# A change to a kernel

A Trainium2 kernel in Tile. Each change is traced through the code before it is run; then its result is given, and at the end why.

## The inputs

From the reference program:

~~~python
D_MODEL = 1024
BATCH = 1
SEQ = 1024
DEPTH = 2
N_MIXERS = 2
N_MLSTM_LAYERS = (DEPTH + N_MIXERS - 1) // N_MIXERS
N_ATTN_LAYERS = DEPTH // N_MIXERS
MLSTM_HEADS = 4
MLSTM_QK_DIM = D_MODEL // (2 * MLSTM_HEADS)
MLSTM_V_DIM = D_MODEL // MLSTM_HEADS
MLSTM_CHUNK = 128
MLSTM_N_GATES = 4 * MLSTM_HEADS
MLSTM_IN_WIDTH = 2 * MLSTM_HEADS * MLSTM_QK_DIM + 2 * D_MODEL + MLSTM_N_GATES
FGATE_BIAS_LO = 3.0
FGATE_BIAS_HI = 6.0
ATTN_HEAD_DIM = 64
ATTN_Q_HEADS = D_MODEL // ATTN_HEAD_DIM
ATTN_KV_HEADS = 4
ATTN_GROUP = ATTN_Q_HEADS // ATTN_KV_HEADS
WINDOW = 128
ATTN_BLOCK = 128
ATTN_IN_WIDTH = (ATTN_Q_HEADS + 2 * ATTN_KV_HEADS) * ATTN_HEAD_DIM
ROPE_THETA = 10000.0
D_FF = -(-(8 * D_MODEL) // (3 * 256)) * 256
EPS = 1e-6
kernel_name = "bidir_mlstm_swa_hybrid_trunk"
_drawn_inputs = setup_inputs
def setup_inputs(seed: int = 0) -> dict:
    key = jax.random.key(seed)
    ks = jax.random.split(key, 16)
    f32 = jnp.float32
    def w(k, shape, fan_in):
        return jax.random.normal(k, shape, f32) * (fan_in ** -0.5)
    x = jax.random.normal(ks[0], (BATCH, SEQ, D_MODEL), f32)
    positions = jnp.broadcast_to(jnp.arange(SEQ, dtype=jnp.int32), (BATCH, SEQ))
    norm_mix_w = 1.0 + 0.02 * jax.random.normal(ks[1], (DEPTH, D_MODEL), f32)
    norm_ffn_w = 1.0 + 0.02 * jax.random.normal(ks[2], (DEPTH, D_MODEL), f32)
    norm_final_w = 1.0 + 0.02 * jax.random.normal(ks[3], (D_MODEL,), f32)
    mlstm_w_in = w(ks[4], (N_MLSTM_LAYERS, D_MODEL, MLSTM_IN_WIDTH), D_MODEL)
    fbias = jnp.linspace(FGATE_BIAS_LO, FGATE_BIAS_HI, MLSTM_HEADS, dtype=f32)
    base = jnp.stack([jnp.zeros_like(fbias), fbias, jnp.zeros_like(fbias), fbias], axis=0)
    mlstm_b_gate = (base[None] + 0.1 * jax.random.normal(ks[5], (N_MLSTM_LAYERS, 4, MLSTM_HEADS), f32)
                    ).reshape(N_MLSTM_LAYERS, MLSTM_N_GATES)
    mlstm_norm_w = 1.0 + 0.02 * jax.random.normal(ks[6], (N_MLSTM_LAYERS, D_MODEL), f32)
    mlstm_w_out = w(ks[7], (N_MLSTM_LAYERS, D_MODEL, D_MODEL), D_MODEL)
    attn_w_in = w(ks[8], (N_ATTN_LAYERS, D_MODEL, ATTN_IN_WIDTH), D_MODEL)
    attn_sink = 0.5 * jax.random.normal(ks[9], (N_ATTN_LAYERS, ATTN_Q_HEADS), f32)
    attn_w_out = w(ks[10], (N_ATTN_LAYERS, ATTN_Q_HEADS * ATTN_HEAD_DIM, D_MODEL), ATTN_Q_HEADS * ATTN_HEAD_DIM)
    ffn_w_in = w(ks[11], (DEPTH, D_MODEL, 2 * D_FF), D_MODEL)
    ffn_w_out = w(ks[12], (DEPTH, D_FF, D_MODEL), D_FF)
    return {"x": x, "positions": positions, "norm_mix_w": norm_mix_w, "norm_ffn_w": norm_ffn_w,
            "norm_final_w": norm_final_w, "mlstm_w_in": mlstm_w_in, "mlstm_b_gate": mlstm_b_gate,
            "mlstm_norm_w": mlstm_norm_w, "mlstm_w_out": mlstm_w_out, "attn_w_in": attn_w_in,
            "attn_sink": attn_sink, "attn_w_out": attn_w_out, "ffn_w_in": ffn_w_in,
            "ffn_w_out": ffn_w_out}
def setup_inputs(seed=0):
    import zlib
    import numpy as np
    out = dict(_drawn_inputs(seed))
    spreads = {}
    factors = {'norm_ffn_w': 2.905,
     'norm_final_w': 8.987,
     'mlstm_norm_w': 4.691,
     'attn_sink': 64.0,
     'attn_w_in': 2.725,
     'attn_w_out': 2.731}
    for name, (base, spread) in spreads.items():
        noise = np.random.default_rng([zlib.crc32(name.encode()), seed]).standard_normal(out[name].shape)
        drawn = base * np.exp(spread * noise) if base else spread * noise
        out[name] = __import__('jax').numpy.asarray(drawn.astype(out[name].dtype))
    for name, factor in factors.items():
        out[name] = (out[name] * factor).astype(out[name].dtype)
    return out
~~~

## The kernel

This version passes the check below. Parts that the changes do not touch are left out, as marked.

~~~python
import math
from contextlib import ExitStack, contextmanager
from fractions import Fraction
import numpy as np
import concourse.bass as bass
import concourse.tile as tile
from concourse import mybir
from concourse._compat import with_exitstack
from concourse.masks import make_identity
F32 = mybir.dt.float32
F32R = mybir.dt.float32r
I32 = mybir.dt.int32
# ... lines 13 to 16 left out
P = 128
S = 1024
D = 1024
KT = D // P
HALF = 512
# ... lines 22 to 25 left out
DFF = 2816
NF = DFF // P
EPS = 1e-6
NEG = -3.0e38
SLAB = 2 * S
UNIT = 1032
N_UNITS = 46
FF_CHUNKS = ((0, 6), (6, 14), (14, 22))
# ... lines 34 to 38 left out
def _pieces(n, bits):
    rest = Fraction("6.28318530717958647692528676655900576839433879875021164194988918461563281257")
    out = []
    for _ in range(n):
# ... lines 43 to 56 left out
class Pair:
    def __init__(self, tiles):
        self.tiles = tiles
    def __getitem__(self, key):
        rows, cols = key
        a, b = cols.start or 0, cols.stop or SLAB
        i = a // S
        assert b <= (i + 1) * S, (a, b)
        return self.tiles[i][rows, a - i * S:b - i * S]
class Trunk:
    def __init__(self, ctx, tc, h):
        self.tc, self.nc, self.h = tc, tc.nc, h
        self.n = 0
        pool = lambda name, bufs: ctx.enter_context(tc.tile_pool(name=name, bufs=bufs))
        self.const = pool("const", 1)
        self.sl = pool("sl", N_UNITS)
        dram = ctx.enter_context(tc.tile_pool(name="keep", bufs=1, space=DRAM))
        self.ykeep = [dram.tile([P, SLAB], F32, name=f"ykeep{i}") for i in range(6)]
        self.hkeep = [[dram.tile([P, S], F32, name=f"hkeep{i}_{f}") for f in range(NF)] for i in range(2)]
        self.gkeep = dram.tile([4, NH, S], F32, name="gkeep")
        self.xkeep = dram.tile([P, KT, S], F32, name="xkeep")
        self.rkeep = dram.tile([4, 64, P], F32, name="rkeep")
        self.bounce = [dram.tile([4, 4, 32, S], F32, name=f"bounce{i}") for i in range(5)]
        self.pending = None
        self.cut_tiles = []
        self.tiles = self.feed(self.sources())
    def nm(self, s):
# ... lines 84 to 94 stand in the diff
    def slab(self, dtype=F32, name="slab"):
        return Pair([self.unit(dtype, name) for _ in range(2)])
    def t(self, shape, dtype, tag, bufs):
        return self.tmp.tile(shape, dtype, name=self.nm(tag), tag=tag, bufs=bufs)
    def t2(self, dtype=F32):
        return self.t([P, HALF], dtype, "t2", self.n_t2)
    def bank(self, tag):
        return self.ps.tile([P, HALF], F32, name=self.nm(tag), tag=tag, bufs=self.banks[tag])
    def setup(self):
        nc, c = self.nc, self.const
        self.nw = c.tile([P, 6, KT], F32, name="nw")
        nc.sync.dma_start(self.nw, self.h["norms"])
        next(self.tiles)
        self.ident = c.tile([P, P], F32, name="ident")
        make_identity(nc, self.ident)
        self.ones_r = c.tile([P, P], F32R, name="ones")
# ... lines 111 to 114 left out
    def sources(self):
# ... lines 116 to 123 left out
        for i in range(2):
            for f in range(NF):
                ffn[i] += cols(h["ffn_in"][i, f])
            for f0, f1 in FF_CHUNKS:
                ffn[i] += [h["ffn_out"][i, d, :, f0 * P:f1 * P] for d in range(KT)]
# ... lines 129 to 134 left out
    def feed(self, srcs):
        def load(i):
            if i >= len(srcs):
                return
            n = srcs[i].shape[-1]
            raw = self.unit(name="raw")[:, :n]
            self.nc.sync.dma_start(raw, srcs[i])
            ready.append((raw, n))
        ready = []
        load(0)
        yield
        for j in range(1, AHEAD):
            load(j)
        for i in range(len(srcs)):
            load(i + AHEAD)
            yield ready.pop(0)
    def cut(self, fast=False):
        nc = self.nc
        r, n = next(self.tiles)
        hi, lo = self.unit(F32R, "wh")[:, :n], self.unit(F32R, "wl")[:, :n]
# ... lines 155 to 160 left out
    def w(self, fast=False):
        return self.cut_tiles.pop() if self.cut_tiles else self.cut(fast=fast)
    def ahead(self):
        if not self.cut_tiles:
            self.cut_tiles.append(self.cut())
    def split(self, hi, lo, src, eng=None):
        self.nc.scalar.activation(hi, src, AF.Copy)
        (eng or self.nc.vector).tensor_tensor(lo, src, hi.bitcast(F32), op=ALU.subtract)
    def split_scaled(self, hi, lo, src, scale):
        self.nc.scalar.activation(hi, src, AF.Copy, scale=scale)
        self.nc.vector.scalar_tensor_tensor(
            lo, src, scale, hi.bitcast(F32), op0=ALU.mult, op1=ALU.subtract
        )
# ... lines 174 to 180 left out
    def product(self, pairs, done, n, rows=P, cols=HALF, bank="mm"):
        st = {}
        def part(i):
            if i == 0:
                p = pairs()
                st["ps"] = self.bank(bank)[:rows, :cols]
                st["jobs"] = three(p[:-1]) + three(p[-1:])
            jobs = st["jobs"]
            for j in range(len(jobs) * i // n, len(jobs) * (i + 1) // n):
                l, r = jobs[j]
                self.nc.tensor.matmul(st["ps"], lhsT=l, rhs=r, start=j == 0, stop=j == len(jobs) - 1)
            if i == n - 1:
                done(st["ps"])
        return [lambda i=i: part(i) for i in range(n)]
    def load_x(self, src):
        self.x = [self.unit(name="x") for _ in range(KT)]
        for half in range(2):
# ... lines 198 to 200 left out
    def keep_x(self, d):
        self.nc.scalar.dma_start(self.xkeep[:, d, :], self.x[d])
# ... lines 203 to 206 left out
    def norm_begin(self, which, kind="plain"):
        self.which = which
        self.seen = [0, 0]
        self.kind = kind
        self.R = self.const.tile([P, S], F32, name=self.nm("R"), tag="R", bufs=1)
        self.rcol = self.const.tile([P, NC], F32, name=self.nm("rcol"), tag="rcol", bufs=1)
        if kind == "plain":
            self.hn = [[None] * KT for _ in range(2)]
# ... lines 215 to 217 left out
        o = half * HALF
        return self.hn[0][k][:, o:o + HALF], self.hn[1][k][:, o:o + HALF]
    def norm_split(self, d, half):
        if half == 0:
            for i, name in enumerate(("hnh", "hnl")):
                self.hn[i][d] = self.unit(F32R, name)
        self.split_scaled(*self.hnv(d, half), self.xv(d, half), self.nw[:, self.which, d:d + 1])
    def norm_square(self, d, half):
        nc = self.nc
        x, acc = self.xv(d, half), self.Rv(half)
        n = self.seen[half]
        self.seen[half] += 1
        if n == 0:
            nc.scalar.activation(acc, x, AF.Square)
            return
        sq = self.t2()
# ... lines 234 to 239 stand in the diff
        a, b = (self.slab() for _ in range(2))
        for d in range(KT):
            x = self.xv(d, half)
            sq = (b if d % 2 else a)[:, d // 2 * HALF:(d // 2 + 1) * HALF]
            if half and d < 6:
                nc.scalar.activation(sq, x, AF.Square)
            else:
                G.tensor_tensor(sq, x, x, op=ALU.mult)
        V.tensor_tensor(a[:, :S], a[:, :S], b[:, :S], op=ALU.add)
        G.tensor_tensor(a[:, S:], a[:, S:], b[:, S:], op=ALU.add)
        yield
        V.tensor_tensor(a[:, :S], a[:, :S], a[:, S:], op=ALU.add)
        V.tensor_tensor(self.Rv(half), a[:, :HALF], a[:, HALF:S], op=ALU.add)
        yield
    def norm_add(self, d, half):
        if self.kind == "plain":
            self.norm_split(d, half)
        self.norm_square(d, half)
    def norm_forms(self, i):
        nc = self.nc
        V, A, G = nc.vector, nc.scalar, nc.gpsimd
        xa, xb = self.x[i], self.x[i + 4]
        wa, wb = (self.nw[:, self.which, d:d + 1] for d in (i, i + 4))
# ... lines 263 to 268 stand in the diff
        V.tensor_tensor(t12[:, lo_], ya[:, hi_], ya[:, lo_], op=ALU.subtract)
# ... lines 270 to 282 stand in the diff
            "t1": two(f12, lo_), "t2": two(f12, hi_), "t3": two(f34, lo_), "t4": two(f34, hi_),
        })
    def rsqrt(self, out, ss, n, tag, w):
        nc = self.nc
        v = self.t([P, w], F32, tag + "v", 2)
        g = self.t([P, w], F32, tag + "g", 2)
        nc.vector.tensor_scalar(v, ss, 1.0 / n, EPS, op0=ALU.mult, op1=ALU.add)
        nc.gpsimd.tensor_tensor(out, v, self.mhalf[:, :w], op=ALU.pow)
        for _ in range(2):
            nc.vector.scalar_tensor_tensor(g, out, -0.5, out, op0=ALU.mult, op1=ALU.mult)
            nc.vector.tensor_tensor(g, g, v, op=ALU.mult)
            nc.vector.scalar_tensor_tensor(out, g, 1.5, out, op0=ALU.add, op1=ALU.mult)
    def norm_sums(self, half):
        nc = self.nc
        pss = self.bank("mx")
        acc = self.Rv(half)
# ... lines 299 to 303 left out
    def spread(self, t, n):
        nc = self.nc
        hi, lo = (self.t2(F32R)[:, :n] for _ in range(2))
# ... lines 307 to 313 left out
        rb = self.bank("mx")[:, :n]
        nc.tensor.matmul(rb, lhsT=self.ones_r, rhs=hi, start=True, stop=False)
        nc.tensor.matmul(rb, lhsT=self.ones_r, rhs=lo, start=False, stop=True)
        nc.scalar.activation(self.R[:, t:t + n], rb, AF.Copy)
# ... lines 318 to 320 left out
    def last_add(self, d, t, n, po):
# ... lines 322 to 324 left out
        acc = self.R[:, t:t + n]
        if d == 0:
            nc.scalar.activation(acc, x, AF.Square)
            return
        sq = self.t2()[:, :n]
        nc.scalar.activation(sq, x, AF.Square)
        if d < KT - 1:
            nc.gpsimd.tensor_tensor(acc, acc, sq, op=ALU.add)
        else:
            self.sq = sq
    def last_sums(self, t, n):
        nc = self.nc
        pss = self.bank("mx")
        m, c = n // P, t // P
        for j in range(m):
            o = slice(t + j * P, t + (j + 1) * P)
            nc.tensor.matmul(pss[:, j:j + 1], lhsT=self.R[:, o], rhs=self.ones[:, 0:1], start=True, stop=False)
            nc.tensor.matmul(
                pss[:, j:j + 1], lhsT=self.sq[:, j * P:(j + 1) * P], rhs=self.ones[:, 0:1], start=False, stop=True
            )
        self.rsqrt(self.rcol[:, c:c + m], pss[:, :m], D, "n", m)
    def last_out(self, t, n):
# ... lines 347 to 349 left out
        o = [o] + [self.slab() for _ in range(KT // m - 1)]
        f = [o[k // m][:, k % m * n:(k % m + 1) * n] for k in range(KT)]
        w = [self.nw[:, self.which, k:k + 1] for k in range(KT)]
# ... lines 353 to 356 left out
        R = self.R[:, t:t + n]
        for k in range(KT):
            if k in late:
                nc.gpsimd.tensor_tensor(f[k], f[k], R, op=ALU.mult)
# ... lines 361 to 367 left out
    def settle(self):
        if self.pending:
            self.pending.pop(0)()
    def Rv(self, half):
        return self.R[:, half * HALF:(half + 1) * HALF]
    def dense_pairs(self, w, half, m=P):
        hi, lo = w
        return [((hi[:, k * m:(k + 1) * m], lo[:, k * m:(k + 1) * m]), self.hnv(k, half)) for k in range(KT)]
    def dense(self, w, half, m=P, bank="mm"):
        box = []
        for f in self.product(lambda: self.dense_pairs(w, half, m), box.append, 1, rows=m, bank=bank):
            f()
        return box[0]
    def v_parts(self, done):
        st = {}
        def part(c, j, n, i):
            if (c, j, i) == (0, 0, 0):
                st["w"] = [self.w(True), self.w(True)]
            half, o = c // 4, (c % 4) * P
            if j == 0 and i == 0:
                st[c] = self.bank("mm")[:, :DV]
            w = st["w"][j]
            pairs = []
            for k in range(4):
                x, e = self.hnv(4 * j + k, half), k * DV
                pairs.append(((x[0][:, o:o + P], x[1][:, o:o + P]), (w[0][:, e:e + DV], w[1][:, e:e + DV])))
            jobs = three(pairs)
            for a in range(len(jobs) * i // n, len(jobs) * (i + 1) // n):
                l, r = jobs[a]
                self.nc.tensor.matmul(
                    st[c], lhsT=l, rhs=r, start=j == 0 and a == 0, stop=j == 1 and a == len(jobs) - 1
                )
            if j == 1 and i == n - 1:
                done(c, st[c])
# ... lines 402 to 435 stand in the diff
            c = slice(k * P, (k + 1) * P)
            l, r = out[left], f[right]
            for a, b in ((0, 0), (0, 1), (1, 0)):
                self.nc.tensor.matmul(
# ... lines 440 to 507 stand in the diff
            if last:
                self.norm_begin(which, "final" if final else "plain")
            ahead = [] if last else list(range(*FF_CHUNKS[ci + 1]))
            def product(po, w, t, n):
                jobs = []
                for k in range(f1 - f0):
                    c = slice(k * P, (k + 1) * P)
                    jobs += three([((w[0][:, c], w[1][:, c]), tuple(h[:, t:t + n] for h in hs[f0 + k]))])
                for j, (l, r) in enumerate(jobs):
                    nc.tensor.matmul(po, lhsT=l, rhs=r, start=j == 0, stop=j == len(jobs) - 1)
            if last and final:
                ws = []
                parts = ((0, HALF), (HALF, 256), (HALF + 256, 256))
                for j, (t, n) in enumerate(parts):
                    for d in range(KT):
                        if j == 0:
                            ws.append(self.w())
                        po = self.bank("mm")[:, :n]
                        product(po, ws[d], t, n)
                        self.last_add(d, t, n, po)
                        if j and d == 0:
                            self.last_sums(*parts[j - 1])
                        if j and d == 2:
                            self.last_out(*parts[j - 1])
                self.last_sums(*parts[-1])
                self.last_out(*parts[-1])
                return
            for d in range(KT):
                w = self.w()
                for half in range(2):
                    po = self.bank("mm")
                    product(po, w, half * HALF, HALF)
                    if half == 0:
                        self.ahead()
                    x = self.xv(d, half)
                    V.tensor_tensor(x, x, po, op=ALU.add)
# ... lines 544 to 551 stand in the diff
    def out_pair(self, ys, last=False):
        nc = self.nc
        st = {}
        def piece(e, half):
            d = D_ORDER[e]
            def pairs():
                if e % 2 == 0 and half == 0:
                    st["w"] = self.w()
                if e % 2 == 1 and half == 0 and not (last and e == KT - 1):
                    self.ahead()
                w = st["w"]
                c = (e % 2) * HALF
                return [
                    (
                        (w[0][:, c + (2 * j + k) * P:c + (2 * j + k + 1) * P], w[1][:, c + (2 * j + k) * P:c + (2 * j + k + 1) * P]),
                        (y[half][:, k * HALF:(k + 1) * HALF], y[half][:, S + k * HALF:S + (k + 1) * HALF]),
                    )
                    for j, y in enumerate(ys) for k in range(2)
                ]
# ... lines 571 to 582 stand in the diff
        raw = self.slab()
        for j in range(2):
            self.nc.sync.dma_start(raw[:, j * S:(j + 1) * S], kept[:, j * S:(j + 1) * S])
        def halves():
            for half in range(2):
                t = self.slab(F32R)
                for j in range(2):
                    o = j * HALF
                    self.split(
                        t[:, o:o + HALF], t[:, S + o:S + o + HALF],
                        raw[:, j * S + half * HALF:j * S + (half + 1) * HALF], self.nc.vector if j else self.nc.gpsimd,
                    )
                y.append(t)
        return halves
    def gates(self):
        nc, h, c = self.nc, self.h, self.rows_pool
        V, A, T = nc.vector, nc.scalar, nc.tensor
        w = self.w()
        bg = c.tile([16, 1], F32, name="bg")
        A.dma_start(bg, h["bgate"])
        rows = self.rows_pool.tile([P, SLAB], F32R, name="rows")
        nc.gpsimd.memset(rows.bitcast(F32), 0.0)
        E = self.t2()[:, :P]
# ... lines 606 to 615 left out
        yield
        ps = []
        for half in range(2):
            ps.append(self.dense(w, half, 16, "pn"))
            yield
        for half in range(2):
            d = gr[:16, half * HALF:(half + 1) * HALF]
            V.tensor_tensor(d, ps[half], self.Rv(half)[:16], op=ALU.mult)
            V.tensor_scalar(d, d, bg, None, op0=ALU.add)
        A.dma_start(self.gkeep.rearrange("k h s -> (k h) s"), gr[:16, :S])
        tl = self.slab()
        gi = iter(range(16))
        tile_ = lambda: (lambda o: tl[:Q, o * P:(o + 1) * P])(next(gi))
        I, F, a, e, z, z2, p, b, M, it = (tile_() for _ in range(10))
        for dst, j in ((F, 2), (I, 0)):
            nc.sync.dma_start(dst, self.gkeep[j:j + 2].rearrange("d h (c l) -> (d h c) l", l=P))
        yield
        V.scalar_tensor_tensor(a, F, -1.0, F, op0=ALU.mult, op1=ALU.max)
        A.activation(e, a, AF.Exp, scale=-1.0)
        V.tensor_scalar(a, e, 2.0, None, op0=ALU.add)
        V.reciprocal(z2, a)
        V.tensor_tensor(z, e, z2, op=ALU.mult)
        V.tensor_tensor(z2, z, z, op=ALU.mult)
# ... lines 639 to 641 left out
        V.scalar_tensor_tensor(p, p, 1.0, z, op0=ALU.add, op1=ALU.mult)
        V.tensor_scalar(F, F, 0.0, None, op0=ALU.min)
# ... lines 644 to 660 left out
        V.tensor_tensor(am, bl, cl, op=ALU.add)
        yield
        pt = self.bank("mx")
# ... lines 664 to 677 left out
        yield
        pm = self.bank("mx")
        T.matmul(pm[:Q, 0:1], lhsT=row[:, 3 * Q:], rhs=self.ones[0:1, 0:1], start=True, stop=True)
        V.tensor_copy(mp, pm[:Q, 0:1])
        V.tensor_tensor(ml, mp, cl, op=ALU.max)
        V.tensor_scalar(nml, ml, -1.0, None, op0=ALU.mult)
        V.tensor_scalar(M, cm, mp, None, op0=ALU.max)
        rw = self.unit(F32R)[:Q, :4 * P].rearrange("p (j l) -> p j l", l=P)
        A.activation(rw[:, 0], M, AF.Copy, scale=-1.0)
        V.scalar_tensor_tensor(rw[:, 1], M, -1.0, rw[:, 0].bitcast(F32), op0=ALU.mult, op1=ALU.subtract)
        A.activation(it, M, AF.Exp, bias=mp, scale=-1.0)
        self.split(rw[:, 2], rw[:, 3], it)
        nc.sync.dma_start(self.rkeep.rearrange("j p l -> p j l"), rw.bitcast(F32))
        for j in range(2):
            for d in range(2):
                r0 = 64 * j + 32 * d
                (nc.sync if d else A).dma_start(
# ... lines 695 to 697 left out
        self.nM, self.it = rows[:, :S], rows[:, S:]
        A.activation(u[:, 1], u[:, 0], AF.Exp, bias=nml)
        V.tensor_tensor(e, b, M, op=ALU.add)
        A.activation(u[:, 2], e, AF.Exp, scale=-1.0)
        yield
        pc = self.bank("mx")
        for j in range(3):
            T.transpose(pc[:, j * Q:(j + 1) * Q], u[:, j], self.ident[:Q, :Q])
        self.col = c.tile([P, 3, Q], F32, name="col")
        V.tensor_copy(self.col.rearrange("p a b -> p (a b)"), pc[:, :3 * Q])
        sp = sm[:, 2:3]
        A.activation(sp, mp, AF.Exp, bias=nml)
        V.tensor_scalar(e[:, :Q], self.ident[:Q, :Q], sp, None, op0=ALU.mult)
        pd = self.bank("mx")
# ... lines 712 to 714 left out
    def cidx(self, c, d, hh):
        return 32 * d + hh * NC + c
    def m_in(self, hh, t):
        nc, h = self.nc, self.h
        V, A = nc.vector, nc.scalar
        st = {}
        def feature(unit, w, half):
            dst = lambda: t["qk" if unit == 0 else "so"][:, w * S + half * HALF:w * S + (half + 1) * HALF]
            def pairs():
                if w == 0 and half == 0:
                    t["qk" if unit == 0 else "so"] = self.slab()
                if half == 0:
                    st["w"] = self.w()
                else:
                    self.ahead()
                return self.dense_pairs(st["w"], half)
            def done(ps):
                if unit == 0 and w == 0:
                    V.scalar_tensor_tensor(
                        dst(), ps, 128.0 ** -0.5, self.Rv(half), op0=ALU.mult, op1=ALU.mult
                    )
                else:
                    V.tensor_tensor(dst(), ps, self.Rv(half), op=ALU.mult)
                if unit:
                    A.activation(dst(), dst(), AF.Sigmoid)
            return self.product(pairs, done, 8)
        def value(c, ps):
            if c == 0:
                t["vx"] = [[], []]
            if c % 4 == 0:
                for i, val in ((0, 1.0), (1, 0.0)):
                    vx = self.sl.tile([P, 4, VX], F32R, name=self.nm("vx"), tag="unit")
# ... lines 747 to 750 left out
            self.split_scaled(*vx, ps, self.rcol[:, c:c + 1])
        fs = sum((feature(u, w, half) for u in range(2) for w in range(2) for half in range(2)), [])
        return fs, self.v_parts(value)
    def m_mix(self, hh, st, keep):
        nc = self.nc
        V, A, G, T = nc.vector, nc.scalar, nc.gpsimd, nc.tensor
        y = []
        def scores(half):
            if half == 0:
                st["s"] = [self.slab(F32R) for _ in range(2)]
            pst = self.bank("mx")
# ... lines 762 to 768 left out
            for d in range(2):
                r = 32 * d + hh
                pm = self.bank("pk")
# ... lines 772 to 775 left out
                w = self.t2()
                for cc in range(4):
                    c = half * 4 + cc
                    A.activation(
                        w[:, cc * P:(cc + 1) * P], pm[:, cc * P:(cc + 1) * P], AF.Exp,
                        bias=self.col[:, 0, self.cidx(c, d, hh):self.cidx(c, d, hh) + 1],
# ... lines 782 to 784 left out
                G.affine_select(
# ... lines 786 to 791 left out
                self.split(t[:, o:o + HALF], t[:, S + o:S + o + HALF], w, G)
        def prep(d, j):
            half = j ^ d
            q, k = st["qk"].tiles
            r = 32 * d + hh
# ... lines 797 to 799 left out
            pi = self.bank("pn")
# ... lines 801 to 804 left out
            f = self.t2()
            V.tensor_tensor(f, q[:, half * HALF:(half + 1) * HALF], pi, op=ALU.mult)
            self.split(st["q"][:, o:o + HALF], st["q"][:, S + o:S + o + HALF], f, V)
            kt = k[:, half * HALF:(half + 1) * HALF]
            if j == 0:
                pk = self.bank("pk")
                for cc in range(4):
                    T.transpose(pk[:, cc * P:(cc + 1) * P], kt[:, cc * P:(cc + 1) * P], self.ident)
                A.activation(kt, pk, AF.Copy)
            f = self.t2()
            V.tensor_tensor(
                f.rearrange("p (c e) -> p c e", c=4), (kt if j else pk).rearrange("p (c e) -> p c e", c=4),
                self.col[:, 1, self.cidx(4 * half, d, hh):self.cidx(4 * half, d, hh) + 4].unsqueeze(2).broadcast_to([P, 4, P]), op=ALU.mult,
            )
            self.split(st["k"][:, o:o + HALF], st["k"][:, S + o:S + o + HALF], f, V)
        cp = [None, None]
        prev = [None, None]
        def part(t, d, cc):
            o = d * HALF + cc * P
            return t[:, o:o + P], t[:, S + o:S + o + P]
        def vxc(c):
            return tuple(st["vx"][i][c // 4][:, c % 4] for i in range(2))
        def state(s, d):
# ... lines 828 to 834 left out
            pk = self.bank("pk")
# ... lines 836 to 838 left out
            else:
                V.scalar_tensor_tensor(
                    cf, cf, self.sp[:, self.cidx(c, d, hh):self.cidx(c, d, hh) + 1], pk[:, :VX], op0=ALU.mult, op1=ALU.add
                )
            cp[d] = (self.t([P, VX], F32R, "cp", 6), self.t([P, VX], F32R, "cp", 6))
            self.split(*cp[d], cf, V)
        def step(s, d):
# ... lines 846 to 849 left out
            pn = self.bank("pn")
# ... lines 851 to 855 left out
            V.scalar_tensor_tensor(
                dn, pn[:, DV:DV + 1], -1.0, self.col[:, 2, self.cidx(c, d, hh):self.cidx(c, d, hh) + 1], op0=ALU.mult, op1=ALU.max
# ... lines 858 to 860 left out
            if s < 4:
                A.activation(hc, pn[:, :DV], AF.Copy, scale=dn)
            else:
# ... lines 864 to 867 left out
                A.activation(junk, hc, AF.Square, accum_out=st["ss"][:, c:c + 1])
# ... lines 869 to 871 left out
        def finish(half, dv):
# ... lines 873 to 880 left out
            pt = self.bank("pn")
# ... lines 882 to 884 left out
            f = self.t2()
            V.scalar_tensor_tensor(
                f, pt, self.nw[:, 5, 2 * hh + dv:2 * hh + dv + 1],
                so[:, dv * S + half * HALF:dv * S + (half + 1) * HALF], op0=ALU.mult, op1=ALU.mult,
            )
            if keep is None:
                o = dv * HALF
                self.split(y[half][:, o:o + HALF], y[half][:, S + o:S + o + HALF], f, G)
            else:
                nc.sync.dma_start(keep[:, dv * S + half * HALF:dv * S + (half + 1) * HALF], f)
# ... lines 895 to 905 left out
    def mlstm(self):
        nc, h = self.nc, self.h
        with ExitStack() as es:
            self.rows_pool = es.enter_context(self.tc.tile_pool(name="rows", bufs=1))
            es.enter_context(self.phase("m", 5, dict(mm=2, pn=2, pk=2, mx=2)))
# ... lines 911 to 913 left out
            next(gates)
            with self.tc.manual_schedule(engines={mybir.EngineType.Activation}):
                sums = [self.norm_direct(half) for half in range(2)]
                for half in range(2):
                    for d in range(KT):
                        self.norm_split(d, half)
                        if half and d == 4:
                            next(sums[0])
                    next(gates)
                    next(sums[half])
                next(sums[1])
            st = [{} for _ in range(NH)]
            ins = [self.m_in(hh, st[hh]) for hh in range(NH)]
            mix = [self.m_mix(hh, st[hh], self.ykeep[hh] if hh < NH - 1 else None) for hh in range(NH)]
            marks = (11, 16, 28, 36, 44)
            norms = [lambda: self.norm_sums(0), lambda: self.norm_rows(0), lambda: self.norm_sums(1), lambda: self.norm_rows(1)]
            for i, f in enumerate(ins[0][0]):
                if i in (1, 3, 4, 7):
                    norms.pop(0)()
                if i in marks:
                    next(gates, None)
# ... lines 935 to 937 left out
            for hh in range(NH):
                early, steps, late, y = mix[hh]
                if hh + 1 < NH:
                    weave(steps, ins[hh + 1][0])
                    nxt = mix[hh + 1][0]
                    both = [late[0], nxt[0], late[1], late[2], nxt[1], late[3], late[4], nxt[2], nxt[3]]
                    weave(both, ins[hh + 1][1])
                else:
                    backs = [self.take_back(self.ykeep[j], y01[j]) for j in range(2)]
                    self.load_x(h["x"])
                    back = lambda: self.take_back(self.ykeep[2], y2)()
                    idle = [lambda: None]
                    a, b = 4, 6
                    weave(steps[:a] + backs + steps[a:b])
                    weave(steps[b:] + [back] + late[:1] + 4 * idle + late[1:] + 4 * idle, self.out_pair(y01))
            self.norm_begin(1, "forms")
            weave(self.out_pair([y2, y], True))
            self.norm_end()
    def rope_tables(self):
        nc = self.nc
        V, A = nc.vector, nc.scalar
        self.cos, self.sin, ang, kh, r1, kl = (self.unit() for _ in range(6))
        invf = self.const.tile([P, 1], F32, name="invf")
        nc.sync.dma_start(invf, self.h["invf"])
# ... lines 962 to 990 stand in the diff
        st = {"late": []}
        def first(half, p1):
            t = st[half] = self.slab()
            a, b, c, d = (t[:, j * HALF:(j + 1) * HALF] for j in range(4))
            o = half * HALF
            V.tensor_tensor(a, p1, self.cos[:, o:o + HALF], op=ALU.mult)
            V.tensor_tensor(d, p1, self.sin[:, o:o + HALF], op=ALU.mult)
        def second(half, p2):
            t = st[half]
            a, b, c, d = (t[:, j * HALF:(j + 1) * HALF] for j in range(4))
            o = half * HALF
            V.tensor_tensor(b, p2, self.sin[:, o:o + HALF], op=ALU.mult)
            V.tensor_tensor(c, p2, self.cos[:, o:o + HALF], op=ALU.mult)
            G.tensor_tensor(a, a, b, op=ALU.subtract)
            G.tensor_tensor(c, c, d, op=ALU.add)
            sp = self.slab(F32R)
            for j, src in ((0, a), (1, c)):
                hi, lo = (sp[:, (j + i) * HALF:(j + i + 1) * HALF] for i in (0, 2))
                if scale is None:
                    self.split(hi, lo, src)
                else:
                    self.split_scaled(hi, lo, src, scale)
# ... lines 1013 to 1017 left out
        def dense(w, half):
            def pairs():
                if half == 0:
                    st["w"] = self.w()
                else:
                    self.ahead()
                if pre and w == 0 and half == 1:
                    self.settle()
                if pre and w == 1 and half == 0:
                    self.settle()
                    pre()
                    for i, p in enumerate(st["late"]):
                        first(i, p)
                return self.dense_pairs(st["w"], half)
            def done(ps):
                if w:
                    second(half, ps)
                elif pre:
                    st["late"].append(ps)
                else:
                    first(half, ps)
            return self.product(pairs, done, 12)
        return sum((dense(w, half) for w in range(2) for half in range(2)), [])
    def load_q(self, g):
        self.qst[g] = [self.slab(F32R) for _ in range(2)]
# ... lines 1043 to 1055 left out
    def attn_values(self):
        def value(c, ps):
            if c == 0:
                self.vt = [
                    [u.rearrange("p (c g a e) -> p c g a e", c=4, g=2, a=2) for u in self.slab(F32R).tiles]
                    for _ in range(2)
                ]
            for j in range(2):
                src = ps[:, j * P:(j + 1) * P].rearrange("p (g e) -> p g e", g=2)
                v = self.vt[j][c // 4]
                self.split_scaled(v[:, c % 4, :, 0], v[:, c % 4, :, 1], src, self.rcol[:, c:c + 1])
# ... lines 1067 to 1071 left out
    def attn_soft(self, g, b, st):
        nc = self.nc
        V, A, G, T = nc.vector, nc.scalar, nc.gpsimd, nc.tensor
# ... lines 1075 to 1077 left out
        def head(hd):
# ... lines 1079 to 1081 left out
            e, (mx, dn, ek) = st["e"], st["m"]
            qst, kk = self.qst[g], self.ks[g]
            ps = self.bank("sc")
            lq = qst[hd // 2][:, (hd % 2) * S + b * P:(hd % 2) * S + (b + 1) * P]
            for j in range(2):
                T.matmul(
                    ps[:, :n], lhsT=lq, rhs=kk[:, j * S + k0 * P:j * S + (k0 + nk) * P],
# ... lines 1089 to 1091 left out
            V.tensor_tensor_reduce(
                out=e[:, hd, :n], in0=ps[:, :n], in1=self.mask[:, m0:m0 + n], scale=1.0, scalar=self.nsink[:, s],
                op0=ALU.add, op1=ALU.min, accum_out=mx[:, c],
            )
            A.activation(e[:, hd, :n], e[:, hd, :n], AF.Exp, bias=mx[:, c], scale=-1.0, accum_out=dn[:, c])
            A.activation(ek[:, c], mx[:, c], AF.Exp, bias=self.sink[:, s])
        def scale(j):
            e, (mx, dn, ek) = st["e"], st["m"]
# ... lines 1100 to 1102 left out
            G.tensor_tensor(
# ... lines 1104 to 1106 left out
    def attn_tr(self, g, b, st):
        k0, nk = self.band(b)
        def block(t):
            pt = self.bank("tp")
            for i, hd in enumerate((0, 2, 1, 3)):
                self.nc.tensor.transpose(pt[:, i * P:(i + 1) * P], st["e"][:, hd, t * P:(t + 1) * P], self.ident)
            hi, lo = self.t2(F32R), self.t2(F32R)
            self.split(hi, lo, pt)
            st.setdefault("p", []).append((hi, lo))
        return [lambda t=t: block(t) for t in range(nk)]
    def attn_pv(self, g, b, st):
        nc = self.nc
        V, A, G = nc.vector, nc.scalar, nc.gpsimd
# ... lines 1120 to 1122 left out
        po = self.bank("mx")
# ... lines 1124 to 1127 left out
        t = self.R[:64, :HALF]
        A.activation(t, po[64:128], AF.Copy)
        o = self.R[:, HALF + b % 2 * 256:HALF + b % 2 * 256 + 256]
# ... lines 1131 to 1139 left out
        else:
# ... lines 1141 to 1144 left out
            self.split(*yy, o2, G)
    def attn_setup(self):
        nc = self.nc
        V, G = nc.vector, nc.gpsimd
        mask = self.mask = self.const.tile([P, 3 * P], F32, name="mask")
        G.memset(mask, 0.0)
        G.affine_select(
# ... lines 1152 to 1154 left out
        G.affine_select(
# ... lines 1156 to 1162 left out
    def attn(self):
# ... lines 1164 to 1169 left out
        with self.phase("a", 6, dict(mm=3, sc=2, tp=2, mx=1)):
# ... lines 1171 to 1179 left out
            st = [{} for _ in units]
# ... lines 1181 to 1185 left out
            for i in range(n + 3):
# ... lines 1187 to 1195 left out
                    j = i + 1 - NQ
                    backs.append(self.take_back(self.ykeep[3 + j], y01[j]))
                if i == NQ:
                    for f in backs:
                        f()
                    self.load_x(self.xkeep)
                if i < NQ:
                    k = len(qs) * (i + 1) // NQ
                    fill, nq = qs[nq:k], k
                else:
                    k = max(0, len(outs) * (i - NQ) // (n + 2 - NQ))
                    fill, no = outs[no:k], k
                weave([lambda m=m: [f() for f in m] for m in main], fill)
            self.norm_begin(3, "forms")
            weave(self.out_pair(self.y23, True))
            self.norm_end()
# ... lines 1212 to 1223 stand in the diff
def trunk(ctx: ExitStack, tc: tile.TileContext, h):
    Trunk(ctx, tc, h).run()
def _pack(w):
    k, n = w.shape[0] // P, w.shape[1]
    return w.reshape(k, P, n).transpose(1, 0, 2).reshape(P, k * n)
def _two(a, b):
    return np.concatenate([_pack(a), _pack(b)], axis=1)
def _pack_out(wo):
    w = wo.reshape(2, 4, P, KT, P)[:, :, :, list(D_ORDER)].reshape(2, 4, P, 2, 4, P).transpose(0, 3, 2, 4, 1, 5)
    return np.ascontiguousarray(w).reshape(4, P, 2 * D)
def arrange(inp):
    g = lambda n: np.asarray(inp[n])
    out = {}
    out["x"] = np.ascontiguousarray(g("x")[0].T.reshape(KT, P, S).transpose(1, 0, 2))
    out["pos"] = np.ascontiguousarray(g("positions").reshape(1, S))
    j = np.arange(P) % 32
# ... lines 1240 to 1253 left out
    for hh in range(NH):
        units.append(_two(w[:, hh * P:(hh + 1) * P], w[:, 512 + hh * P:512 + (hh + 1) * P]))
        o = 2048 + hh * DV
        units.append(_two(w[:, o:o + P], w[:, o + P:o + DV]))
        wv = w[:, 1024 + hh * DV:1024 + (hh + 1) * DV]
# ... lines 1259 to 1272 left out
    out["ffn_in"] = np.ascontiguousarray(
        fi.reshape(2, KT, P, 2, NF, P).transpose(0, 4, 2, 3, 1, 5)
    ).reshape(2, NF, P, 2 * D)
    out["ffn_out"] = np.ascontiguousarray(
        fo.reshape(2, NF, P, KT, P).transpose(0, 3, 2, 1, 4)
    ).reshape(2, KT, P, NF * P)
    return out
def kernel(**inputs):
# ... lines 1281 to 1289 left out
    h["out"] = nc.dram_tensor("out_0_dram", (P, KT, S), F32, kind="ExternalOutput").ap()
# ... lines 1291 to 1294 left out
    return np.ascontiguousarray(o.transpose(1, 0, 2).reshape(D, S).T).reshape(1, S, D)
~~~

## The check

Each version is built for the chip and then run in the instruction-level simulator with its race detector on. The run must end, and the outputs must be finite and agree with the reference within bounds. A version can fail by a data race, a semaphore race, a deadlock, NaN or inf, wrong values, a read of memory that it has not written, or a refusal by the build. The simulator fills memory that was never written with NaN and refuses most reads of bytes that still belong to an earlier tile. Tile gives a tile its slot at its first write; tiles of one tag take their slots in the order in which the code first writes them, while other ready work may be reordered; a deadlock over slots is found when the kernel is built. The race detector takes semaphore waits and drains, with what follows from them, as order. Queue order serves between TensorE's matmuls and transposes, except in the row-tile case below; on another engine it does not order a compute instruction's write after an earlier compute instruction's read, whatever the distance. It also counts as data races, when nothing orders them, two engines on one PSUM bank and 32-partition quadrant, reads included; two matmuls from different row tiles of one tiling mode into one bank and quadrant; and two Pool instructions in which different Q7 cores both read or both write the same 16 partitions, the cores being counted from each operand's start partition. A wait on an engine's compute instruction covers its earlier compute instructions. Most reads of SBUF or PSUM bytes last written under another tensor's name are refused, padding included.

## Change 1, to the kernel above

~~~diff
--- before.py
+++ after.py
@@ -84,11 +84,11 @@
         self.n += 1
         return f"{s}_{self.n}"
     @contextmanager
-    def phase(self, name, n_t2, banks):
+    def phase(self, name, n_t2, banks, spare=False):
         tc = self.tc
         with tc.tile_pool(name=name, bufs=2) as tmp:
             with tc.tile_pool(name=name + "p", bufs=2, space=PSUM) as ps:
-                self.tmp, self.n_t2, self.ps, self.banks = tmp, n_t2, ps, banks
+                self.tmp, self.n_t2, self.ps, self.banks, self.spare = tmp, n_t2, ps, banks, spare
                 yield
     def unit(self, dtype=F32, name="slab"):
         return self.sl.tile([P, UNIT], dtype, name=self.nm(name), tag="unit")[:, :S]
@@ -234,6 +234,15 @@
         nc.scalar.activation(sq, x, AF.Square)
         eng = nc.vector if n == KT - 1 else nc.gpsimd
         eng.tensor_tensor(acc, acc, sq, op=ALU.add)
+    def norm_square_row(self, d):
+        nc = self.nc
+        if not self.seen[0]:
+            nc.scalar.activation(self.R, self.x[d], AF.Square)
+        else:
+            sq = self.unit(name="sq")
+            nc.scalar.activation(sq, self.x[d], AF.Square)
+            nc.vector.tensor_tensor(self.R, self.R, sq, op=ALU.add)
+        self.seen = [n + 1 for n in self.seen]
     def norm_direct(self, half):
         nc = self.nc
         V, G = nc.vector, nc.gpsimd
@@ -263,6 +272,10 @@
         lo_, hi_ = slice(0, HALF), slice(HALF, S)
         f1 = self.unit(F32R, "f1")
         self.split_scaled(f1[:, lo_], f1[:, hi_], xa[:, lo_], wa)
+        pair = lambda n: (self.unit(F32R, n + "h"), self.unit(F32R, n + "l"))
+        f23 = pair("f23")
+        self.split_scaled(*f23, xb, wb)
+        f12 = pair("f12")
         ya = self.unit(name="ya")
         A.activation(ya, xa, AF.Copy, scale=wa)
         t12, t34 = self.unit(name="t12"), self.unit(name="t34")
@@ -270,13 +283,9 @@
         V.scalar_tensor_tensor(t12[:, hi_], xb[:, hi_], wb, t12[:, lo_], op0=ALU.mult, op1=ALU.subtract)
         V.scalar_tensor_tensor(t34[:, lo_], xb[:, hi_], wb, ya[:, hi_], op0=ALU.mult, op1=ALU.subtract)
         V.scalar_tensor_tensor(t34[:, hi_], xb[:, lo_], wb, t12[:, hi_], op0=ALU.mult, op1=ALU.subtract)
-        pair = lambda n: (self.unit(F32R, n + "h"), self.unit(F32R, n + "l"))
-        f12 = pair("f12")
-        self.split(*f12, t12, G)
-        f23 = pair("f23")
-        self.split_scaled(*f23, xb, wb)
+        self.split(*f12, t12)
         f34 = pair("f34")
-        self.split(*f34, t34, G)
+        self.split(*f34, t34)
         two = lambda f, c: (f[0][:, c], f[1][:, c])
         self.forms.append({
             "b11": (f1[:, lo_], f1[:, hi_]), "b21": two(f23, lo_), "b22": two(f23, hi_),
@@ -402,34 +411,35 @@
         order = [(0, 0), (1, 0), (0, 1), (1, 1)] + [(c, j) for c in range(2, NC) for j in range(2)]
         return [lambda c=c, j=j, i=i: part(c, j, 2, i) for c, j in order for i in range(2)]
     def left(self):
-        V, G = self.nc.vector, self.nc.gpsimd
+        V = self.nc.vector
         g, u = next(self.tiles)[0], next(self.tiles)[0]
         lo_, hi_ = slice(0, HALF), slice(HALF, S)
         a11, a12, a21, a22 = g[:, lo_], g[:, hi_], u[:, lo_], u[:, hi_]
-        s12, s34 = (self.t([P, S], F32, "s", 3) for _ in range(2))
+        wide = (lambda: self.t([P, S], F32, "s", 3)) if self.spare else (lambda: self.unit(name="s"))
+        s12, s34 = wide(), wide()
         pair = lambda n: (self.unit(F32R, n + "h"), self.unit(F32R, n + "l"))
         two = lambda f, c: (f[0][:, c], f[1][:, c])
         out = {}
         def one():
             wa = pair("wa")
-            self.split(*wa, g, G)
+            self.split(*wa, g)
             out["a11"], out["a12"] = two(wa, lo_), two(wa, hi_)
             V.tensor_tensor(s12[:, lo_], a21, a22, op=ALU.add)
             V.tensor_tensor(s12[:, hi_], s12[:, lo_], a11, op=ALU.subtract)
         def two_():
-            wb = pair("wb")
-            self.split(*wb, s12, G)
-            out["s1"], out["s2"] = two(wb, lo_), two(wb, hi_)
             V.tensor_tensor(s34[:, lo_], a11, a21, op=ALU.subtract)
             V.tensor_tensor(s34[:, hi_], a12, s12[:, hi_], op=ALU.subtract)
+            wc = pair("wc")
+            self.split(*wc, s34)
+            out["s3"], out["s4"] = two(wc, lo_), two(wc, hi_)
         def three_():
-            wc = pair("wc")
-            self.split(*wc, s34, G)
-            out["s3"], out["s4"] = two(wc, lo_), two(wc, hi_)
+            wb = pair("wb")
+            self.split(*wb, s12)
+            out["s1"], out["s2"] = two(wb, lo_), two(wb, hi_)
         def four():
             wd = self.unit(F32R, "wd")
             out["a22"] = (wd[:, lo_], wd[:, hi_])
-            self.split(*out["a22"], a22, G)
+            self.split(*out["a22"], a22)
         return out, [one, two_, three_, four]
     def seven(self, out, ps, left, right, start=True, stop=True):
         for k, f in enumerate(self.forms):
@@ -440,68 +450,72 @@
                     ps, lhsT=l[a][:, c], rhs=r[b], start=start and k + a + b == 0,
                     stop=stop and k == 3 and a == 1, skip_group_check=True,
                 )
-    def ffn_up(self, i, between=None):
+    def ffn_up(self, i):
         nc = self.nc
         V, A, G = nc.vector, nc.scalar, nc.gpsimd
-        cur, todo = self.left()
-        for f in todo:
-            f()
+        cur, self.first = self.first, None
+        self.hs = {}
         for f in range(NF):
-            if f == 1 and between:
-                between()
-            nxt, todo = self.left() if f + 1 < NF else (None, [])
+            if f + 1 < NF:
+                nxt, todo = self.left()
+            else:
+                nxt, todo = None, [lambda k=k: self.hidden(i, k) for k in range(FF_CHUNKS[0][1] - 2)]
             more = lambda: todo.pop(0)() if todo else None
             hs = self.unit(name="hs")
             R0, R1 = self.Rv(0), self.Rv(1)
-            pa, pb = self.bank("mm"), self.bank("mm")
+            pa = self.bank("mm")
             self.seven(cur, pa, "a11", "b11")
             p1 = self.t2()
             A.activation(p1, pa, AF.Copy)
+            pe = self.bank("mm")
+            self.seven(cur, pe, "s4", "b22")
+            more()
+            self.seven(cur, pa, "a12", "b21", start=False)
+            pb = self.bank("mm")
+            self.seven(cur, pb, "s2", "t2")
             self.settle()
-            self.seven(cur, pb, "s2", "t2")
             u2 = self.t2()
             V.tensor_tensor(u2, pb, p1, op=ALU.add)
-            more()
-            self.seven(cur, pa, "a12", "b21", start=False)
+            pc = self.bank("mm")
+            self.seven(cur, pc, "s1", "t1")
             self.settle()
+            V.tensor_tensor(u2, pc, u2, op=ALU.add)
             g0 = self.t2()
             V.tensor_tensor(g0, pa, R0, op=ALU.mult)
             A.activation(g0, g0, AF.Silu)
             G.tensor_tensor(g0, g0, R0, op=ALU.mult)
+            V.tensor_tensor(u2, pe, u2, op=ALU.add)
+            V.tensor_tensor(u2, u2, R1, op=ALU.mult)
+            A.activation(u2, u2, AF.Silu)
+            G.tensor_tensor(u2, u2, R1, op=ALU.mult)
             more()
             self.seven(cur, pb, "s3", "t3", start=False)
             u3 = self.t2()
             V.tensor_tensor(u3, pb, p1, op=ALU.add)
-            pc = self.bank("mm")
-            self.seven(cur, pc, "s1", "t1")
-            more()
             c22 = self.t2()
             V.tensor_tensor(c22, pc, u3, op=ALU.add)
+            V.tensor_tensor(hs[:, HALF:], u2, c22, op=ALU.mult)
+            more()
             pd = self.bank("mm")
             self.seven(cur, pd, "a22", "t4")
             V.tensor_tensor(u3, pd, u3, op=ALU.add)
             V.tensor_tensor(hs[:, :HALF], g0, u3, op=ALU.mult)
             more()
-            self.seven(cur, pc, "s4", "b22", start=False)
-            V.tensor_tensor(u2, pc, u2, op=ALU.add)
-            V.tensor_tensor(u2, u2, R1, op=ALU.mult)
-            A.activation(u2, u2, AF.Silu)
-            G.tensor_tensor(u2, u2, R1, op=ALU.mult)
-            V.tensor_tensor(hs[:, HALF:], u2, c22, op=ALU.mult)
             nc.scalar.dma_start(self.hkeep[i][f], hs)
             cur = nxt
-    def ffn_down(self, i, which, final=False, spill=None):
-        nc = self.nc
-        V, G = nc.vector, nc.gpsimd
-        def load(f):
-            raw = self.unit(name="hraw")
-            nc.sync.dma_start(raw, self.hkeep[i][f])
-            hl = self.unit(F32R, "hh"), self.unit(F32R, "hl")
-            self.split(*hl, raw, V if f % 2 else G)
-            return hl
-        hs = {}
-        for f in range(*FF_CHUNKS[0]):
-            hs[f] = load(f)
+    def hidden(self, i, f):
+        raw = self.unit(name="hraw")
+        self.nc.sync.dma_start(raw, self.hkeep[i][f])
+        self.hs[f] = self.unit(F32R, "hh"), self.unit(F32R, "hl")
+        self.split(*self.hs[f], raw)
+    def ffn_down(self, i, which, final=False, spill=None, side=()):
+        nc = self.nc
+        V = nc.vector
+        side = iter(side)
+        hs = self.hs
+        for f in range(len(hs), FF_CHUNKS[0][1]):
+            self.hidden(i, f)
+        self.ahead()
         self.load_x(self.xkeep)
         for ci, (f0, f1) in enumerate(FF_CHUNKS):
             last = ci == len(FF_CHUNKS) - 1
@@ -544,8 +558,10 @@
                     if last:
                         self.norm_add(d, half)
                 if ahead:
-                    n = ahead.pop(0)
-                    hs[n] = load(n)
+                    self.hidden(i, ahead.pop(0))
+                if ci < 2:
+                    for _ in range(2):
+                        next(side, None)
                 if last and spill is not None:
                     self.keep_x(d)
         self.norm_end()
@@ -571,12 +587,16 @@
             def done(po):
                 x = self.xv(d, half)
                 nc.vector.tensor_tensor(x, x, po, op=ALU.add)
-                if last:
-                    self.norm_add(d, half)
-                    if e % 2 and half:
-                        self.norm_forms(e // 2)
-                        self.keep_x(e // 2)
-                        self.keep_x(e // 2 + 4)
+                if last and e % 2 and half:
+                    i = e // 2
+                    if i == 3:
+                        self.first, todo = self.left()
+                        for f in todo:
+                            f()
+                    self.norm_forms(i)
+                    for k in (i, i + 4):
+                        self.norm_square_row(k)
+                        self.keep_x(k)
             return self.product(pairs, done, 6)
         return sum((piece(e, half) for e in range(KT) for half in range(2)), [])
     def take_back(self, kept, y):
@@ -962,29 +982,45 @@
         pi = r1.bitcast(I32)
         nc.sync.dma_start(pi, self.h["pos"].broadcast_to([P, S]))
         V.tensor_copy(kl, pi)
+        yield
         V.tensor_scalar(ang, kl, invf, None, op0=ALU.mult)
+        yield
         V.tensor_scalar(kh, ang, 1.0 / (TWO_PI * 4096.0), MAGIC, op0=ALU.mult, op1=ALU.add)
+        yield
         V.tensor_scalar(kh, kh, -MAGIC, 4096.0, op0=ALU.add, op1=ALU.mult)
+        yield
         q = _pieces(9, 7)
         V.scalar_tensor_tensor(r1, kh, -q[0], ang, op0=ALU.mult, op1=ALU.add)
+        yield
         for x in q[1:4]:
             V.scalar_tensor_tensor(r1, kh, -x, r1, op0=ALU.mult, op1=ALU.add)
+            yield
         V.tensor_scalar(kl, r1, 1.0 / TWO_PI, MAGIC, op0=ALU.mult, op1=ALU.add)
+        yield
         V.tensor_scalar(kl, kl, -MAGIC, None, op0=ALU.add)
+        yield
         seq = [(kh, q[0]), (kh, q[1])]
         for j in range(7):
             seq += [(kh, q[j + 2]), (kl, q[j])]
         r = ang
         for kk, x in seq:
             V.scalar_tensor_tensor(r, kk, -x, r, op0=ALU.mult, op1=ALU.add)
+            yield
         lim = 3.1415925
         V.tensor_scalar(kl, r, lim, -lim, op0=ALU.min, op1=ALU.max)
+        yield
         A.activation(self.sin, kl, AF.Sin)
+        yield
         V.tensor_scalar(r1, r, 1.5707963267948966, None, op0=ALU.add)
+        yield
         V.tensor_scalar(kh, r1, 3.141592653589793, -TWO_PI, op0=ALU.is_gt, op1=ALU.mult)
+        yield
         V.tensor_tensor(r1, r1, kh, op=ALU.add)
+        yield
         V.tensor_scalar(r1, r1, lim, -lim, op0=ALU.min, op1=ALU.max)
+        yield
         A.activation(self.cos, r1, AF.Sin)
+        yield
     def rope_in(self, u, scale, pre=None):
         nc = self.nc
         V, G = nc.vector, nc.gpsimd
@@ -1212,12 +1248,12 @@
     def run(self):
         self.setup()
         self.mlstm()
-        with self.phase("f0", 9, dict(mm=6, mx=2)):
+        with self.phase("f0", 9, dict(mm=6, mx=2), True):
             self.attn_setup()
-            self.ffn_up(0, between=self.rope_tables)
-            self.ffn_down(0, 2, spill=self.xkeep)
+            self.ffn_up(0)
+            self.ffn_down(0, 2, spill=self.xkeep, side=self.rope_tables())
         self.attn()
-        with self.phase("f1", 9, dict(mm=6, mx=2)):
+        with self.phase("f1", 9, dict(mm=6, mx=2), True):
             self.ffn_up(1)
             self.ffn_down(1, 4, final=True)
 @with_exitstack
~~~

### Trace

1. The diff, in order.
- `phase` gains `spare`; only f0 and f1 pass True.
- `norm_square_row` is new: ScalarE Square over 1024 columns, a VectorE add into `self.R`, one "unit" tile `sq`.
- `norm_forms` first-writes f23 before ya and splits on VectorE instead of GpSimd.
- `left` takes s12/s34 from tag "s" or "unit", swaps the wb and wc stages, and splits on VectorE.
- `ffn_up` takes `cur` from `self.first`, adds a fifth "mm" bank pe, reorders the products, and calls `hidden` in the last trip.
- `hidden` replaces the inner `load`; `ffn_down` gains `side`, an early `ahead()`, and two `next(side, None)` per d while `ci < 2`.
- `out_pair` builds `self.first` at i == 3 and squares whole rows.
- `rope_tables` becomes a generator, now driven from `ffn_down` instead of called in `ffn_up`.

2. Is the weight order kept when `left` runs inside `out_pair`? `ahead()` is skipped at `last and e == KT - 1`, so `cut_tiles` is empty once the fourth out weight is popped. The two `next(self.tiles)` at i == 3 therefore return the first ffn_in pair. `self.spare` is False in phases m and a, so s12/s34 are units from `self.sl`, which outlives the phase. The order holds.

3. Does `norm_square_row` see finished rows? It runs at `e % 2 and half`, the same point where `norm_forms(i)` already needed x[i] and x[i+4]. The first call has `seen[0] == 0`, so Square writes all of `self.R`; seven adds follow, and `seen` ends [8, 8]. `norm_end` is left out. Operands are fp32 SBUF, legal on ScalarE and VectorE.

4. Is `ffn_up` still the same arithmetic?
- u2: old s2t2 + p1 + (s1t1 + s4b22) in pc. New: pb + p1, then + pc, then + pe. Equal.
- u3: pb after s2t2 and s3t3 (start=False), plus p1. Unchanged.
- c22: pc + u3, with pc holding only s1t1 in both versions. Then u3 gains a22t4. Equal.
- pe starts its own bank with start=True, so no open group shares its bits. Two settles precede the first read of R0 and R1, as before.

5. PSUM: five "mm" tiles per trip against 6 buffers, plus two "mx", make 8 banks. Trip 1's pa takes the sixth, and pe reuses trip 0's pa, whose last reader is the g0 multiply. That multiply needs no later bank. Each VectorE add has only one PSUM input, the other being SBUF, within the Trainium skill's PSUM limit of one tensor input there. No cycle follows.

6. `more()` is called four times per trip, and `left` returns four stages, so `cur` is complete at each swap. `two_` reads s12[:, hi_], written in `one`; `three_` splits s12, both halves written in `one`. At f = 21, `todo` is hidden 0..3, each reading hkeep rows stored in trips 0..3. `ffn_down` then runs hidden 4 and 5 from `range(len(hs), 6)`, and `ahead` continues with 6.

7. Could the 46 units lock up? In `ffn_down` at ci = 1, d = 7: 16 units for chunk 1, 14 for the seven loaded pairs of chunk 2, 8 for x, 2 for w, about 4 for raw and cut, and 3 for rope. That is about 47. `AHEAD` is left out, so the raw count is not exact. A blocked wl does not stop the half-1 matmuls of d = 7: they use w, hs and an mm bank, and their completion releases 18 units. This crowding is not a cycle.

8. Does `side` run `rope_tables` to its end? Each `next` runs up to one yield. The yields, in order:
- kl copy 1; ang 2; kh 3 and 4; r1 with q[0] 5;
- `q[1:4]` three trips, 6 to 8; kl 9 and 10;
- `seq` has 2 + 7·2 = 16 entries, 11 to 26;
- clamp into kl 27; `A.activation(self.sin, kl, AF.Sin)` 28;
- r1 add 29; kh 30; r1 add 31; r1 clamp 32;
- `A.activation(self.cos, r1, AF.Sin)` then yield 33.
The cosine is emitted only by the 33rd `next`.

9. How many calls are made? `if ci < 2: for _ in range(2): next(side, None)` sits in `for d in range(KT)`, outside the half loop. KT = 1024 // 128 = 8. At ci = 0, d = 0 runs steps 1 and 2, and d = 7 runs 15 and 16. At ci = 1, d = 0 runs 17 and 18, d = 5 runs 27 and 28 (sin), and d = 7 runs 31 and 32. At ci = 2 none run. The total is 32, so the generator stops after the r1 clamp.

10. Does another line finish it? `side = iter(side)` is local to `ffn_down`, and the generator is created only in the argument `side=self.rope_tables()`. After the chunk loop comes `self.norm_end()`, which holds no reference to it. No printed line keeps a handle that unseen attention code could advance. The `self.cos` activation is never issued. The old call from `between` ran the whole function, including that write.

11. Who reads it? `first` in `rope_in` does `V.tensor_tensor(a, p1, self.cos[:, o:o + HALF], op=ALU.mult)`, and `second` reads `self.cos` for c. `self.cos` was assigned at the first `next`, so there is no attribute error, but no instruction puts the cosine into the tile. A tile gets its slot at its first write, and when it is first read this one has no written bytes of its own: the access is to never-written or foreign data.

12. Weighing: data flow, banks and weight order close. The missing 33rd step is certain on every schedule and precedes any attention result. NaN would only be a consequence of the unwritten read. The forecast is failure by reading the unwritten cosine table.

Verdict before the run: it reads memory that it has not written, or goes out of bounds (chance of passing: 3 in 100).

### Result

The version read memory that it had not written, or went out of bounds.

~~~text
RuntimeError: Attempt to read data for sbuf tensor slab_1436_8292 (id: 1047) accessed memory that's potentially conflicting with
  - wh_1609_9589 (line 94, id: 1180)
~~~

## Trying a fix

Steps 8 to 11 found it: 32 calls against a 33rd step. The name slab_1436 fits the unnamed unit `self.cos`; wh_1609, from line 94, is likely a weight tile in that slot. The cosine must join the 32nd step, so the clamp's `yield` goes.

~~~diff
--- before.py
+++ after.py
@@ -1019,5 +1019,4 @@
         yield
         V.tensor_scalar(r1, r1, lim, -lim, op0=ALU.min, op1=ALU.max)
-        yield
         A.activation(self.cos, r1, AF.Sin)
         yield
~~~

With 32 yields, the last call at `ci == 1`, `d == 7` issues both the clamp and the cosine, ahead of every attention read. The new risk is one more unit near the 46-unit limit. It follows the matmuls that release the 16 units of chunk 1, and the next weights are already cut, so no slot cycle is expected. Attention and the second FFN could still hide another fault, but a pass is likelier. Chance of passing: 85 in 100.

The patched version passed the check.

The patched version passes, which confirms that moving the cosine into the 32nd call closes the fault and that the added unit causes no slot deadlock; it was not run on a chip. The patch cures the fault, since the table is really written before the attention code. It gives up one interleaving point, between the last clamp and the cosine. The count now fits exactly, with no spare call: one more `yield` before the cosine would bring the fault back unless `side` is drained.

## Why change 1 failed

The deciding rule comes from the check's statement: most reads of SBUF or PSUM bytes last written under another tensor's name are refused. That a generator's last write needs enough `next` calls comes from the code. Before the change, `between()` ran the whole of `rope_tables` in one call, so no count could cut the table short. On a chip (not run) the failing version would multiply by weight or other stale data and give wrong attention; that follows from the code.

The trace in hindsight. Steps 8 to 11 decided it: 33 yields, 16·2 = 32 calls, no other holder of the generator, and readers of `self.cos`. They hold on a recount.

The result settles step 11's alternative, "never-written or foreign data": foreign, a "wh" tile. Step 7 rested on the left-out `AHEAD`; the patched version has the same unit pool, also writes the cosine in the second chunk at d = 7, and ends, so the lock-up that step 7 asks about does not occur there. Step 2 used left-out lines of `sources` for the weight order, and step 10 leaned on the left-out `norm_end`, though `side` is local. The run showed no second fault.

To carry over. When a straight-line builder becomes a generator advanced by a fixed number of `next` calls, count its yields, including those in loops, against the calls made, and check that the last write that later code needs lies within them, or run the generator to its end before that code.
